# A change to a kernel

A Trainium2 kernel in Tile for eight cores. Each change is traced through the code before it is run; then its result is given, and at the end why.

## The inputs

From the reference program:

~~~python
D_MODEL = 2048
BATCH = 1
SEQ = 256
DEPTH = 1
N_META = 16
GRID_W = 64
ROW_WIN = 8
COL_WIN = 16
NA_HEAD_DIM = 64
NA_WIDTH = D_MODEL // 2
NA_HEADS = NA_WIDTH // NA_HEAD_DIM
SSM_WIDTH = D_MODEL // 2
SSM_GROUP = 16
SSM_GROUPS = SSM_WIDTH // SSM_GROUP
SSM_STATE = 64
DT_MIN = 1e-3
DT_MAX = 1e-1
D_FF = ((8 * D_MODEL // 3 + 255) // 256) * 256
CONV_W = 3
RMS_EPS = 1e-6
IN_SPLITS = [NA_WIDTH, 2 * NA_WIDTH, 3 * NA_WIDTH, 3 * NA_WIDTH + SSM_WIDTH,
             3 * NA_WIDTH + SSM_WIDTH + D_MODEL]
IN_COLS = 3 * NA_WIDTH + SSM_WIDTH + 2 * D_MODEL
kernel_name = "hybrid_natten_s5_convffn_encoder"
~~~

The reference program's inputs, by name, type and shape, before any split over the cores:

~~~text
x: bfloat16 [1, 256, 2048]
meta_tokens: bfloat16 [16, 2048]
norm1_g: bfloat16 [1, 2048]
w_in: bfloat16 [1, 2048, 8192]
na_rpb: bfloat16 [1, 16, 15, 31]
ssm_lam_re: bfloat16 [1, 2, 64, 64]
ssm_lam_im: bfloat16 [1, 2, 64, 64]
ssm_log_step: bfloat16 [1, 2, 64]
ssm_b_re: bfloat16 [1, 2, 64, 64, 16]
ssm_b_im: bfloat16 [1, 2, 64, 64, 16]
ssm_c_re: bfloat16 [1, 2, 64, 16, 64]
ssm_c_im: bfloat16 [1, 2, 64, 16, 64]
ssm_d: bfloat16 [1, 1024]
w_glu: bfloat16 [1, 1024, 1024]
w_proj_na: bfloat16 [1, 1024, 2048]
w_proj_ssm: bfloat16 [1, 1024, 2048]
w_out: bfloat16 [1, 2048, 2048]
norm2_g: bfloat16 [1, 2048]
w_up: bfloat16 [1, 2048, 11264]
conv_w: bfloat16 [1, 3, 5632]
conv_b: bfloat16 [1, 5632]
w_down: bfloat16 [1, 5632, 2048]
final_g: bfloat16 [2048]
~~~

## The kernel

This version passes the check below. Parts that the changes do not touch are left out, as marked.

~~~python
import math
from contextlib import ExitStack
import concourse.bass as bass
import concourse.tile as tile
from concourse import mybir
BF = mybir.dt.bfloat16
F32 = mybir.dt.float32
ACT = mybir.ActivationFunctionType
ALU = mybir.AluOpType
AX = mybir.AxisListType
ET = mybir.EngineType
D = 2048
L = 272
NM = 16
FFC = 704
EPS = 1e-6
NEG = -1e30
TC = 8
NCH = L // TC
TOK = [(0, NM), (NM, 128), (NM + 128, 128)]
C0 = 14
M2 = L - C0
TOK2 = [(0, 2), (2, 128), (130, 128)]
NP = 17
def input_shard_spec():
    s8 = ("core_a", "core_b", "hbm")
# ... lines 27 to 46 left out
def kernel(tc: tile.TileContext, ins: dict, outs: list) -> None:
    nc = tc.nc
    V, S, G, T, SP = nc.vector, nc.scalar, nc.gpsimd, nc.tensor, nc.sync
    RG = [list(range(8))]
    out2 = outs[0].rearrange("b l d -> (b l) d")
    pid = SP.partition_id()
    with (
        tc.sbuf_pool(name="sb", bufs=1) as sb,
        tc.tile_pool(name="ps", bufs=3, space=bass.MemoryType.PSUM) as psp,
    ):
        def ps(shape, dt=F32, name="pt", tag="P"):
            return psp.tile(shape, dt, name=name, tag=tag, bufs=2 if tag == "X" else 3)
        def tl(shape, dt, name, tag=None):
            return sb.tile(shape, dt, name=name, tag=tag or name)
        def after(dma, ins):
            tc.add_manual_dep(dma.ins, ins.ins.name,
                              mybir.DependencyInfo(mybir.DependencyClass.Sync, mybir.DependencyReason.DATA))
        yg = tl([128, 8, M2], BF, "yg")
        og = tl([128, 8, M2], BF, "og")
        zg = tl([128, 8, M2], BF, "zg")
        mg = [tl([128, 8, M2], BF, f"mg{i}") for i in range(2)]
        hg = [tl([128, 8, M2], BF, f"hg{i}") for i in range(2)]
        pg = tl([8, M2], F32, "pg")
        shared = [yg, og, zg, pg] + mg + hg
        with tc.collective(replica_groups=RG, shared_outs=[t[:] for t in shared], sems=len(shared)) as cc:
            slot = {id(t): s for t, s in zip(shared, cc.sems)}
            def gather(dst, src, pat):
                s = slot[id(dst)]
                inc = cc.remote_dma_broadcast_einops(dst[:], src, remote_sem=s, repeat=pat)
                trig_ = cc.last_trigger
                cc.wait_inc(s, inc, acquire=[dst[:]])
                return trig_
            manual = ExitStack()
# ... lines 80 to 92 left out
            xh = [tl([128, 2, 1024], BF, f"xh{i}") for i in range(2)]
            SP.dma_start(out=xm[:], in_=ins["meta_tokens"][:, :])
            for hf in range(2):
                SP.dma_start(out=xh[hf][:], in_=ins["x"][0, :, hf * 1024:(hf + 1) * 1024]
                             .rearrange("(t p) c -> p t c", p=128))
            def xsrc(c, f):
                if c == 0:
                    return xm[:, f * 128:(f + 1) * 128]
                return xh[f // 8][:, c - 1, (f % 8) * 128:(f % 8 + 1) * 128]
# ... lines 102 to 134 left out
            epsc = tl([128, 1], F32, "epsc")
            V.memset(epsc[:], EPS)
            onesf = tl([8, 128], F32, "onesf")
            V.memset(onesf[:], 1.0)
            isd = 1.0 / math.sqrt(D)
            wps_ = ps([128, 128], F32, "warm", tag="S")
# ... lines 141 to 160 left out
            def load_win(n, idx, cuts):
                t = tl([128, 16, 128], BF, "wi_" + n, tag=f"w4_{idx}")
                m = 16 // cuts
                for c in range(cuts):
                    SP.dma_start(out=t[:, c * m:(c + 1) * m, :],
                                 in_=w_in[c * m * 128:(c + 1) * m * 128, bass.ds(col[n], 128)]
                                 .rearrange("(t p) n -> p t n", p=128))
                wi[n] = t
# ... lines 169 to 189 left out
            wus = [None] * 8
            def load_wu(pieces, behind=None):
                for j, ah in pieces:
                    w, lo = (384, 0) if j < 4 else (320, 384)
                    kq = j % 4
                    if wus[j] is None:
                        wus[j] = tl([128, 2, 4, w], BF, f"wu{j}", tag=["xT", "xh0", "xh1", "hl", "fp", "gp", "wx", "hh"][j])
                    d_ = SP.dma_start(out=wus[j][:, ah],
                                      in_=w_up[kq * 512:(kq + 1) * 512, bass.ds(pid * FFC + ah * 5632 + lo, w)]
                                      .rearrange("(t p) n -> p t n", p=128))
                    if behind is not None:
                        after(d_, behind)
            def wup(k, ah, i):
                j, c = (k // 4, i) if i < 3 else (4 + k // 4, i - 3)
                return wus[j][:, ah, k % 4, c * 128:(c + 1) * 128]
            def rows_to_cols(vec, n, name):
                vps = ps([128, 96], BF, "vps", tag="S")
                T.transpose(vps[:, 0:n], vec[0:n, :], idb[0:n, 0:n])
                vf = tl([128, n], F32, name)
                V.tensor_copy(vf[:], vps[:, 0:n])
                return vf
# ... lines 211 to 230 left out
            NQ = 17 + NCH
# ... lines 232 to 235 left out
            MAGIC = 12582912.0
            TWO_PI = 6.283185
            phv = ph[:].rearrange("s d p k -> s (d p) k")
            trig, trc = [], []
            for nm, sh in [("sn", 0.0), ("cs", 0.25)]:
                rnd = tl([128, 8, NQ], F32, "rnd" + nm, tag="rnd")
                if sh:
                    V.tensor_scalar(out=phv, in0=phv, scalar1=sh, scalar2=None, op0=ALU.add)
                V.tensor_scalar(out=rnd[:], in0=phv, scalar1=MAGIC, scalar2=-MAGIC, op0=ALU.add, op1=ALU.add)
                V.tensor_tensor(out=rnd[:], in0=phv, in1=rnd[:], op=ALU.subtract)
                sc = -TWO_PI if nm == "sn" else TWO_PI
                t = tl([128, 8, 17], F32, nm)
                S.activation(out=t[:], in_=rnd[:, :, 0:17], func=ACT.Sin, scale=sc)
                trig.append(t)
                t = tl([128, 8, NCH], BF, nm + "c")
                S.activation(out=t[:], in_=rnd[:, :, 17:NQ], func=ACT.Sin, scale=sc)
                trc.append(t)
            sn, cs = trig
            snc, csc = trc
# ... lines 255 to 257 left out
            sqs = []
            def transposes(b):
                fs = range(3 * b, min(16, 3 * b + 3))
                xp = ps([128, 3, L], BF, "xp")
                for f in fs:
                    for c, (o, n) in enumerate(TOK):
                        T.transpose(xp[:, f - fs[0], o:o + n], xsrc(c, f), idb[0:n, 0:n])
                return xp, fs
            def evac(b, xp, fs):
                V.tensor_copy(xT[:, fs[0]:fs[-1] + 1, :], xp[:, 0:len(fs), :])
            def scaled(fs):
                for f in fs:
                    V.tensor_scalar(out=hh[:, f, :], in0=xT[:, f, :], scalar1=g1[:, f:f + 1],
                                    scalar2=None, op0=ALU.mult)
            def squares(b, fs):
                m = len(fs)
                sqx = tl([128, 3, L], BF, f"sqx{b}", tag=["pb0", "pb1", "tg0", "tg1", "tf0", "tf1"][b])
                sqs.append(sqx)
                x_ = xT[:, fs[0]:fs[0] + m, :]
                if b > 2:
                    S.activation(out=sqx[:, 0:m], in_=x_, func=ACT.Square)
                else:
                    G.tensor_tensor(out=sqx[:, 0:m], in0=x_, in1=x_, op=ALU.mult)
            pxf = tl([128, 2, 8, 8, 16], BF, "pxf")
            pxg = tl([128, 2, 8, 9, 16], BF, "pxg")
            def spread(px, lo, n, eng):
                for ri, x_ in enumerate((pr, pi)):
                    eng(px[:, ri], x_[:, :, lo:lo + n].unsqueeze(3).to_broadcast([128, 8, n, 16]))
            warm_ars = tl([128, 1], F32, "warm_ars")
            S.activation(out=warm_ars[:], in_=epsc[:], func=ACT.Abs_reciprocal_sqrt, bias=epsc[:])
            up_ = ps([128, L], tag="X")
            sums = ps([128, L], F32, "sums", tag="X")
            def u_mm(b):
                for f in range(3 * b, min(16, 3 * b + 3)):
                    T.matmul(up_[:], wi["u"][:, f, :], hh[:, f, :], start=(f == 0), stop=(f == 15))
            def sum_mm(b, first=False, last=False):
                m = min(16, 3 * b + 3) - 3 * b
                for f in range(m):
                    T.matmul(sums[:], onesb[:], sqs[b][:, f], start=(first and f == 0), stop=(last and f == m - 1))
            prev = None
            for b in range(6):
# ... lines 299 to 304 left out
                if b == 4:
                    sum_mm(0, first=True)
                if b == 5:
                    sum_mm(1)
                evac(b, *cur)
                if prev:
                    scaled(prev[1])
                prev = cur
                if b == 0:
                    msk = tl([128, 2], F32, "msk")
                    V.tensor_reduce(out=msk[:, 0:1], in_=idf[:].rearrange("s (a g c) -> s a g c", g=2, c=16)[:, :, 0, :],
                                    axis=AX.XY, op=ALU.add)
                    V.tensor_scalar(out=msk[:, 1:2], in0=msk[:, 0:1], scalar1=-1.0, scalar2=1.0, op0=ALU.mult, op1=ALU.add)
# ... lines 318 to 320 left out
                    V.tensor_tensor(out=pr[:], in0=magv, in1=cs[:], op=ALU.mult)
                    V.tensor_tensor(out=pi[:], in0=magv, in1=sn[:], op=ALU.mult)
                    spread(pxf, 0, 8, S.copy)
                squares(b, cur[1])
            scaled(prev[1])
            sum_mm(3)
            u_mm(4)
            sum_mm(2)
            sum_mm(4)
            u_mm(5)
            sum_mm(5, last=True)
# ... lines 332 to 339 left out
            for jj in range(4):
                G.tensor_copy(sel[:, jj, 96:128].rearrange("s (g c) -> s g c", g=2),
                              idb[:].rearrange("s (g k c) -> s g k c", g=2, k=4)[:, :, jj, :])
            spread(pxg, 8, 9, G.tensor_copy)
            l1 = tl([128, 2, 8], F32, "l1")
            for d in range(2):
                ix = 9 if d == 0 else 15
                V.tensor_scalar(out=l1[:, 0, 4 * d:4 * d + 4], in0=pr[:, 4 * d:4 * d + 4, ix], scalar1=-1.0, scalar2=None, op0=ALU.add)
                V.tensor_copy(l1[:, 1, 4 * d:4 * d + 4], pi[:, 4 * d:4 * d + 4, ix])
            den = tl([128, 8], F32, "den")
            t8 = tl([128, 8], F32, "t8")
            V.tensor_tensor(out=den[:], in0=lre, in1=lre, op=ALU.mult)
            V.tensor_tensor(out=t8[:], in0=lim, in1=lim, op=ALU.mult)
            V.tensor_tensor(out=den[:], in0=den[:], in1=t8[:], op=ALU.add)
            V.reciprocal(out=den[:], in_=den[:])
            ld = tl([128, 2, 8], F32, "ld")
            V.tensor_tensor(out=ld[:, 0], in0=lre, in1=den[:], op=ALU.mult)
            V.tensor_tensor(out=ld[:, 1], in0=lim, in1=den[:], op=ALU.mult)
            ka = tl([128, 2, 8], F32, "ka")
            kc = tl([128, 2, 8], F32, "kc")
            V.tensor_tensor(out=ka[:], in0=l1[:], in1=ld[:, 0:1].to_broadcast([128, 2, 8]), op=ALU.mult)
            V.tensor_tensor(out=kc[:], in0=l1[:], in1=ld[:, 1:2].to_broadcast([128, 2, 8]), op=ALU.mult)
            kr = tl([128, 8], F32, "kr")
            ki = tl([128, 8], F32, "ki")
            V.tensor_tensor(out=kr[:], in0=ka[:, 0], in1=kc[:, 1], op=ALU.subtract)
            V.tensor_tensor(out=ki[:], in0=ka[:, 1], in1=kc[:, 0], op=ALU.add)
            def low_pieces(f0):
                hx = tl([128, 2, L], F32, f"hx{f0}", tag=["ph", "rnd", "xh0", "xh1"][f0 // 2 % 4])
                for f in (f0, f0 + 1):
                    S.activation(out=hx[:, f - f0, :], in_=xT[:, f, :], func=ACT.Copy, scale=g1[:, f:f + 1])
                G.tensor_tensor(out=hl[:, f0:f0 + 2, :], in0=hx[:], in1=hh[:, f0:f0 + 2, :], op=ALU.subtract)
            def mms(p, w, r, start, stop, c0=0, ks=range(16)):
                for k in ks:
                    T.matmul(p[:], w(k), r[:, k, c0:L], start=(start and k == 0), stop=(stop and k == 15))
            def gate_mm(n, i, ks=range(16), p=None, tag="X"):
                if p is None:
                    p = ps([128, M2], tag=tag)
                mms(p, lambda k: gw[n, k // 8][:, k % 8, i * 128:(i + 1) * 128], hh, True, True, C0, ks)
                return p
            sg = {}
            def gate_in(n, i, p):
                gt = tl([128, M2], BF, f"gt{n}{i}")
                V.tensor_tensor(out=gt[:], in0=p[:], in1=r1b[:, C0:L], op=ALU.mult)
                S.activation(out=gt[:], in_=gt[:], func=ACT.Tanh, scale=0.5)
                sg[n, i] = gt
            def gate_out(n, i):
                sc = 0.5 if n == "gn" else 0.25
                V.tensor_scalar(out=sg[n, i][:], in0=sg[n, i][:], scalar1=sc, scalar2=sc, op0=ALU.mult, op1=ALU.add)
            low_pieces(0)
            r1b = tl([128, L], F32, "r1b")
            S.activation(out=r1b[:], in_=sums[:], func=ACT.Abs_reciprocal_sqrt, scale=1.0 / D, bias=epsc[:])
            bb = tl([128, 2, 8, 16], BF, "bb")
            b1 = tl([128, 2, 8, 16], F32, "b1")
# ... lines 393 to 396 left out
            V.tensor_tensor(out=bb[:, 0], in0=b1[:, 0], in1=b2[:, 1], op=ALU.add)
            V.tensor_tensor(out=bb[:, 1], in0=b2[:, 0], in1=b1[:, 1], op=ALU.subtract)
            r1t = tl([128, 3], F32, "r1t")
            rtp = ps([128, 4], F32, "rtp", tag="S")
            for c, (o, n) in enumerate(TOK):
                T.matmul(rtp[0:n, c:c + 1], r1b[0:1, o:o + n], onesf[0:1, 0:1], start=True, stop=True)
            vfd = rows_to_cols(vecd, 32, "vfd")
            g2 = vfd[:, 0:2]
            dgd = tl([128, 128], BF, "dgd")
            V.tensor_scalar(out=dgd[:], in0=idf[:], scalar1=vfd[:, 2:3], scalar2=None, op0=ALU.mult)
            low_pieces(2)
# ... lines 408 to 416 left out
            qp, kp = ps([128, L], name="qp"), ps([128, L], name="kp")
            mms(qp, lambda k: wi["q"][:, k, :], hh, True, False)
            def u4_copies(js):
                for p in range(4):
                    for jj in js:
                        o_, i_ = u4[32 * jj:32 * jj + 32, p, :], u[32 * p:32 * p + 32, jj::4]
                        (V.tensor_copy, S.copy, G.tensor_copy, G.tensor_copy)[jj](o_, i_)
            def products(px, n, nm, ri, terms):
                ts = []
                for q_, (x_, p_) in enumerate(terms):
                    t = tl([128, 8, n, 16], BF, f"{nm}{ri}{q_}", tag=f"{nm}{q_}")
                    V.tensor_tensor(out=t[:], in0=px[:, p_], in1=x_.unsqueeze(2).to_broadcast([128, 8, n, 16]), op=ALU.mult)
                    ts.append(t)
                return ts
# ... lines 431 to 433 left out
            def chunk_w(ri):
                ts = products(pxf, 8, "tf", ri, [(bb[:, 0], 0), (bb[:, 1], 1)] if ri == 0 else [(bb[:, 0], 1), (bb[:, 1], 0)])
                for g in range(2):
                    sl = slice(64 * g, 64 * g + 64)
                    V.tensor_tensor(out=fp[sl, ri, :, :, g, :], in0=ts[0][sl], in1=ts[1][sl],
                                    op=ALU.add if ri else ALU.subtract)
                for b8 in (2 * ri, 2 * ri + 1):
                    tp = ps([128, 8, 128], BF, "tp", tag="S")
                    for i in range(8):
                        ix = b8 * 8 + i
                        dp, j4 = (ix // 2) % 8, ix % 2
                        T.transpose(tp[:, i, :], fp[:, ri, dp, 4 * j4:4 * j4 + 4].rearrange("s j g c -> s (j g c)"), idb[:])
                    S.copy(out=wxv[:, b8 * 8:b8 * 8 + 8, :], in_=tp[:])
            low_pieces(4)
            chunk_w(0)
            u = tl([128, L], BF, "u")
            V.tensor_tensor(out=u[:], in0=up_[:], in1=r1b[:], op=ALU.mult)
            V.tensor_copy(r1t[0:NM, 0:1], rtp[0:NM, 0:1])
            V.tensor_copy(r1t[:, 1:3], rtp[:, 1:3])
            mms(kp, lambda k: wi["k"][:, k, :], hh, True, False)
            u4_copies([1])
            u4_copies([2, 3])
            low_pieces(6)
            low_pieces(8)
            chunk_w(1)
            u4_copies([0])
            vps_ = ps([128, L], name="vps_")
            mms(vps_, lambda k: wi["v"][:, k, :], hh, True, True)
            xps = [ps([128, 8, NCH], F32, f"xs{ri}", tag="S") for ri in range(2)]
            xsb = tl([128, 2, 8, NCH], BF, "xsb")
            def chunk_sum(ri):
                for dp in range(8):
                    for j4 in range(2):
                        T.matmul(xps[ri][:, dp, :], wx[:, ri, dp, j4, :], u4v[:, dp % 4, :, j4],
                                 start=(j4 == 0), stop=(j4 == 1))
                S.copy(out=xsb[:, ri], in_=xps[ri][:])
            chunk_sum(0)
            chunk_sum(1)
            vts = tl([128, L], BF, "vts", tag="pb1")
            S.copy(out=vts[:], in_=vps_[:])
            low_pieces(10)
            low_pieces(12)
            low_pieces(14)
            for ri in range(2):
# ... lines 478 to 490 left out
            for d in range(2):
                kps = ps([128, 9, 16], F32, "kps", tag="S")
                for p in range(4):
                    dp = d * 4 + p
                    for ri in range(2):
                        T.matmul(kps[32 * p:32 * p + 32, :, :],
                                 fp[:, ri, dp, 7 if d == 0 else 0].rearrange("s g c -> s (g c)"),
                                 gp[:, ri, dp].rearrange("s k c -> s (k c)"),
                                 start=(ri == 0), stop=(ri == 1), tile_position=(0, 32 * p))
                S.copy(out=kq_[:, d], in_=kps[:])
            gn0 = gate_mm("gn", 0)
            vt = tl([128, 3, 128], BF, "vt")
# ... lines 503 to 549 left out
            q = tl([128, L], F32, "q")
            V.scalar_tensor_tensor(out=q[:], in0=qp[:], scalar=0.125, in1=r1b[:], op0=ALU.mult, op1=ALU.mult)
            gate_in("gn", 0, gn0)
            kk = tl([128, L], F32, "kk")
# ... lines 554 to 559 left out
            def scores(i):
                h, qt = i // 2, i % 2
                hs = slice(64 * h, 64 * h + 64)
                qs = slice(NM + 128 * qt, NM + 128 * qt + 128)
                sp = ps([128, L], F32, "sp", tag="X" if i in (1, 2) else "S")
                T.matmul(sp[:], q[hs, qs], kk[hs, :], start=True, stop=False)
                T.matmul(sp[:, NM:L], idr[:], bt[:, h, 2 - 2 * qt:6 - 2 * qt, :].rearrange("s i c -> s (i c)"),
                         start=False, stop=True)
                sps[i] = sp
            def top(i):
                V.tensor_reduce(out=mx[:, i:i + 1], in_=sps[i][:], axis=AX.X, op=ALU.max, negate=True)
            def expo(i):
                pb = tl([128, L], BF, f"pb_{i}", tag=["pb0", "pb1", "zb", "xsb"][i])
                S.activation(out=pb[:], in_=sps[i][:], func=ACT.Exp, bias=mx[:, i:i + 1], accum_out=rs[:, i:i + 1])
                pbs[i] = pb
            def norm(i):
                V.reciprocal(out=rs[:, i:i + 1], in_=rs[:, i:i + 1])
                V.tensor_scalar(out=pbs[i][:], in0=pbs[i][:], scalar1=rs[:, i:i + 1], scalar2=None, op0=ALU.mult)
            def flip(i):
                h, qt = i // 2, i % 2
                if qt == 0:
                    tps[h] = ps([128, 3, 256], BF, "tpp")
                tp, tm = tps[h][:, 0:2], tps[h][0:NM, 2]
                pb = pbs[i]
                for kt in range(2):
                    T.transpose(tp[:, kt, 128 * qt:128 * qt + 128], pb[:, NM + 128 * kt:NM + 128 * kt + 128], idb[:])
                T.transpose(tm[:, 128 * qt:128 * qt + 128], pb[:, 0:NM], idb[:])
                if qt == 1:
                    V.tensor_copy(pt[:, h], tp)
                    S.copy(out=ptm[:, h], in_=tm)
# ... lines 590 to 629 left out
            gate_out("gn", 0)
# ... lines 631 to 635 left out
            gn1 = gate_mm("gn", 1, range(8), tag="P")
# ... lines 637 to 647 left out
            flip(1)
# ... lines 649 to 666 left out
            gate_mm("gn", 1, range(8, 16), gn1)
            gate_in("gn", 1, gn1)
# ... lines 669 to 684 left out
            gate_in("gs", 0, gate_mm("gs", 0))
            gate_in("gs", 1, gate_mm("gs", 1))
            gate_out("gn", 1)
            gate_out("gs", 0)
            gate_out("gs", 1)
            vfc = rows_to_cols(vecc, 32, "vfc")
            def cw(i, t, n=128):
                c = 5 * i + t if t < 5 else 20 + i
                return vfc[0:n, c:c + 1]
            mt_ = [tl([128, M2], F32, f"mt{i}") for i in range(2)]
            for i in range(2):
# ... lines 696 to 698 left out
                V.tensor_tensor(out=mt_[i][:], in0=yz[:], in1=sg["gs", i][:], op=ALU.mult)
            mxs = tl([128, 2, M2], BF, "mxs")
            for i in range(2):
# ... lines 702 to 705 left out
                V.tensor_tensor(out=t[:], in0=yn[:], in1=sg["gn", i][:], op=ALU.mult)
# ... lines 707 to 738 left out
            FO = [0, 1, 2, 3, 5, 4]
            wtl = tl([128, 16, 128], BF, "wtl", tag="xm")
            def up_w(i, half):
                if i == 5:
                    return lambda t: wtl[:, t]
                return lambda t: wup(t, half, i)
            def up_mm(p, sl, o_, j):
                for r in range(8):
                    T.matmul(p[:, 0:M2 - o_], sl(2 * r + j), hg[j][:, r, o_:M2], start=(j == 0 and r == 0),
                             stop=(j == 1 and r == 7))
            pa0, pg0 = ps([128, M2 - 1]), ps([128, M2 - 1], tag="X")
# ... lines 750 to 752 left out
            r2p = ps([128, M2], F32, "r2p", tag="S")
            T.matmul(r2p[:], onesf[:], pg[:], start=True, stop=True)
# ... lines 755 to 760 left out
        wd = [None] * 6
        wdv = ins["w_down"][0].rearrange("(r f) n -> f r n", f=FFC)
        def load_wd(pieces, behind):
            for i in pieces:
                n = 128 if i < 5 else 64
                t = tl([n, 8, 256], BF, f"wd{i}", tag=["w4_1", "w4_2", "w4_3", "w4_0", "tf0", "tf1"][i])
                after(SP.dma_start(out=t[:], in_=wdv[i * 128:i * 128 + n, :, :]), behind)
                wd[i] = t
        load_wd([0, 1, 2], i_p)
        ag = [tl([128 if i < 5 else 64, 8, 256], BF, f"ag{i}", tag=["yg", "og", "zg", "mg0", "mg1", "kb"][i]) for i in range(6)]
        fg = [tl([128, 8, 258], BF, f"fg{i}", tag=["pxf", "pxg"][i]) for i in range(2)]
        shared = ag + fg
        with tc.collective(replica_groups=RG, shared_outs=[t[:] for t in shared], sems=len(shared)) as cc:
            slot = {id(t): s for t, s in zip(shared, cc.sems)}
            for i in FO:
# ... lines 776 to 780 left out
                        pa, pgt = ps([128, M2 - 1]), ps([128, M2 - 1], tag="X")
# ... lines 782 to 788 left out
                    both = ps([128, M2 - 1], tag="X")
# ... lines 790 to 804 left out
                t_a = gather(ag[i], at[:], "R p f -> S p R f")
# ... lines 806 to 809 left out
            mo = tl([128, 2], F32, "mo")
            fpss = [ps([128, 256], F32, f"fps{tt}", tag="S") for tt in range(2)]
            with tc.manual_schedule(engines={ET.PE}):
# ... lines 813 to 817 left out
                for tt, i in [(0, i) for i in a_] + [(1, i) for i in a_[:2]] + [(0, z_)] + [(1, i) for i in a_[2:] + [z_]]:
                    n = 128 if i < 5 else 64
                    for r in range(8):
                        T.matmul(fpss[tt][:], ag[i][0:n, r, tt * 128:(tt + 1) * 128], wd[i][0:n, r, :],
                                 start=False, stop=(i == z_ and r == 7))
            for tt in range(2):
                fps = fpss[tt]
                fm = tl([128, 258], BF, f"fm{tt}", tag=f"mt{tt}")
                junk2 = tl([128, 256], BF, f"junk2{tt}", tag=f"mz{tt}")
                S.activation(out=junk2[:], in_=fps[:], func=ACT.Square, scale=isd,
                             accum_out=mo[:, tt:tt + 1])
                V.tensor_tensor(out=fm[:, 0:256], in0=fps[:], in1=gfb[:], op=ALU.mult)
                V.tensor_copy(fm[:, 256:257], mo[:, tt:tt + 1])
                V.tensor_tensor(out=fm[:, 257:258], in0=mo[:, tt:tt + 1], in1=fm[:, 256:257], op=ALU.subtract)
# ... lines 832 to 834 left out
                V.tensor_reduce(out=m3[:], in_=fg[tt][:, :, 256:258], axis=AX.XY, op=ALU.add)
                S.activation(out=r3[:], in_=m3[:], func=ACT.Abs_reciprocal_sqrt, bias=epsc[:])
                ot = tl([128, 8, 256], BF, f"ot{tt}", tag=f"w4_{4 + tt}")
                V.tensor_scalar(out=ot[:, 0:5], in0=fg[tt][:, 0:5, 0:256], scalar1=r3[:], scalar2=None, op0=ALU.mult)
                S.activation(out=ot[:, 5:8], in_=fg[tt][:, 5:8, 0:256], func=ACT.Copy, scale=r3[:])
# ... lines 840 to 843 left out
~~~

## The check

Each version is built for the chip and then run in the instruction-level simulator with its race detector on. The run must end, and the outputs must be finite and agree with the reference within bounds. A version can fail by a data race, a semaphore race, a deadlock, NaN or inf, wrong values, a read of memory that it has not written, or a refusal by the build. The simulator fills memory that was never written with NaN and refuses most reads of bytes that still belong to an earlier tile. Tile gives a tile its slot at its first write; tiles of one tag take their slots in the order in which the code first writes them, while other ready work may be reordered; a deadlock over slots is found when the kernel is built. The race detector takes semaphore waits and drains, with what follows from them, as order. Queue order serves between TensorE's matmuls and transposes, except in the row-tile case below; on another engine it does not order a compute instruction's write after an earlier compute instruction's read, whatever the distance. It also counts as data races, when nothing orders them, two engines on one PSUM bank and 32-partition quadrant, reads included; two matmuls from different row tiles of one tiling mode into one bank and quadrant; and two Pool instructions in which different Q7 cores both read or both write the same 16 partitions, the cores being counted from each operand's start partition. A wait on an engine's compute instruction covers its earlier compute instructions. Most reads of SBUF or PSUM bytes last written under another tensor's name are refused, padding included.

## Change 1, to the kernel above

~~~diff
--- before.py
+++ after.py
@@ -70,9 +70,9 @@
         shared = [yg, og, zg, pg] + mg + hg
         with tc.collective(replica_groups=RG, shared_outs=[t[:] for t in shared], sems=len(shared)) as cc:
             slot = {id(t): s for t, s in zip(shared, cc.sems)}
-            def gather(dst, src, pat):
+            def gather(dst, src, pat, **kw):
                 s = slot[id(dst)]
-                inc = cc.remote_dma_broadcast_einops(dst[:], src, remote_sem=s, repeat=pat)
+                inc = cc.remote_dma_broadcast_einops(dst[:], src, remote_sem=s, repeat=pat, **kw)
                 trig_ = cc.last_trigger
                 cc.wait_inc(s, inc, acquire=[dst[:]])
                 return trig_
@@ -92,6 +92,8 @@
             xm = tl([NM, D], BF, "xm")
             xh = [tl([128, 2, 1024], BF, f"xh{i}") for i in range(2)]
             SP.dma_start(out=xm[:], in_=ins["meta_tokens"][:, :])
+            xm8 = tl([128, 256], BF, "xm8")
+            SP.dma_start(out=xm8[:], in_=ins["meta_tokens"][:, :].rearrange("t (e f) -> (t e) f", e=8))
             for hf in range(2):
                 SP.dma_start(out=xh[hf][:], in_=ins["x"][0, :, hf * 1024:(hf + 1) * 1024]
                              .rearrange("(t p) c -> p t c", p=128))
@@ -134,7 +136,7 @@
             V.tensor_copy(idr[:].rearrange("p (r c) -> p r c", r=2), idb[:].rearrange("p (r c) -> p r c", r=2)[:, :, ::-1])
             epsc = tl([128, 1], F32, "epsc")
             V.memset(epsc[:], EPS)
-            onesf = tl([8, 128], F32, "onesf")
+            onesf = tl([128, 128], F32, "onesf")
             V.memset(onesf[:], 1.0)
             isd = 1.0 / math.sqrt(D)
             wps_ = ps([128, 128], F32, "warm", tag="S")
@@ -237,11 +239,28 @@
             TWO_PI = 6.283185
             phv = ph[:].rearrange("s d p k -> s (d p) k")
             trig, trc = [], []
+            ssq = tl([128, 5], F32, "ssq")
+            def square(i, x_):
+                junk = tl([128, 1024], BF, f"sqx{i}", tag=f"tf{i % 2}")
+                S.activation(out=junk[:, 0:x_.shape[-1]], in_=x_, func=ACT.Square, accum_out=ssq[:, i:i + 1])
+            den = tl([128, 8], F32, "den")
+            t8 = tl([128, 8], F32, "t8")
+            ld = tl([128, 2, 8], F32, "ld")
+            fill = iter([
+                lambda: V.tensor_tensor(out=den[:], in0=lre, in1=lre, op=ALU.mult),
+                lambda: V.tensor_tensor(out=t8[:], in0=lim, in1=lim, op=ALU.mult),
+                lambda: V.tensor_tensor(out=den[:], in0=den[:], in1=t8[:], op=ALU.add),
+                lambda: V.reciprocal(out=den[:], in_=den[:]),
+                lambda: V.tensor_tensor(out=ld[:, 0], in0=lre, in1=den[:], op=ALU.mult),
+                lambda: V.tensor_tensor(out=ld[:, 1], in0=lim, in1=den[:], op=ALU.mult)])
+            next(fill)()
             for nm, sh in [("sn", 0.0), ("cs", 0.25)]:
                 rnd = tl([128, 8, NQ], F32, "rnd" + nm, tag="rnd")
                 if sh:
                     V.tensor_scalar(out=phv, in0=phv, scalar1=sh, scalar2=None, op0=ALU.add)
+                next(fill)()
                 V.tensor_scalar(out=rnd[:], in0=phv, scalar1=MAGIC, scalar2=-MAGIC, op0=ALU.add, op1=ALU.add)
+                next(fill)()
                 V.tensor_tensor(out=rnd[:], in0=phv, in1=rnd[:], op=ALU.subtract)
                 sc = -TWO_PI if nm == "sn" else TWO_PI
                 t = tl([128, 8, 17], F32, nm)
@@ -250,12 +269,15 @@
                 t = tl([128, 8, NCH], BF, nm + "c")
                 S.activation(out=t[:], in_=rnd[:, :, 17:NQ], func=ACT.Sin, scale=sc)
                 trc.append(t)
+                if nm == "sn":
+                    square(0, xm8[:])
+                    square(1, xh[0][:, 0, :])
+            next(fill)()
             sn, cs = trig
             snc, csc = trc
             xT = tl([128, 16, L], BF, "xT")
             hh = tl([128, 16, L], BF, "hh")
             hl = tl([128, 16, L], BF, "hl")
-            sqs = []
             def transposes(b):
                 fs = range(3 * b, min(16, 3 * b + 3))
                 xp = ps([128, 3, L], BF, "xp")
@@ -269,15 +291,6 @@
                 for f in fs:
                     V.tensor_scalar(out=hh[:, f, :], in0=xT[:, f, :], scalar1=g1[:, f:f + 1],
                                     scalar2=None, op0=ALU.mult)
-            def squares(b, fs):
-                m = len(fs)
-                sqx = tl([128, 3, L], BF, f"sqx{b}", tag=["pb0", "pb1", "tg0", "tg1", "tf0", "tf1"][b])
-                sqs.append(sqx)
-                x_ = xT[:, fs[0]:fs[0] + m, :]
-                if b > 2:
-                    S.activation(out=sqx[:, 0:m], in_=x_, func=ACT.Square)
-                else:
-                    G.tensor_tensor(out=sqx[:, 0:m], in0=x_, in1=x_, op=ALU.mult)
             pxf = tl([128, 2, 8, 8, 16], BF, "pxf")
             pxg = tl([128, 2, 8, 9, 16], BF, "pxg")
             def spread(px, lo, n, eng):
@@ -285,15 +298,15 @@
                     eng(px[:, ri], x_[:, :, lo:lo + n].unsqueeze(3).to_broadcast([128, 8, n, 16]))
             warm_ars = tl([128, 1], F32, "warm_ars")
             S.activation(out=warm_ars[:], in_=epsc[:], func=ACT.Abs_reciprocal_sqrt, bias=epsc[:])
+            square(2, xh[0][:, 1, :])
+            square(3, xh[1][:, 0, :])
+            square(4, xh[1][:, 1, :])
             up_ = ps([128, L], tag="X")
             sums = ps([128, L], F32, "sums", tag="X")
+            s8 = tl([128, NM], F32, "s8")
             def u_mm(b):
                 for f in range(3 * b, min(16, 3 * b + 3)):
                     T.matmul(up_[:], wi["u"][:, f, :], hh[:, f, :], start=(f == 0), stop=(f == 15))
-            def sum_mm(b, first=False, last=False):
-                m = min(16, 3 * b + 3) - 3 * b
-                for f in range(m):
-                    T.matmul(sums[:], onesb[:], sqs[b][:, f], start=(first and f == 0), stop=(last and f == m - 1))
             prev = None
             for b in range(6):
                 cur = transposes(b)
@@ -302,15 +315,13 @@
                         T.matmul(wps_[:], wrm[:], wrm[:], start=True, stop=True)
                 else:
                     u_mm(b - 2)
-                if b == 4:
-                    sum_mm(0, first=True)
-                if b == 5:
-                    sum_mm(1)
                 evac(b, *cur)
                 if prev:
                     scaled(prev[1])
                 prev = cur
                 if b == 0:
+                    V.tensor_reduce(out=s8[:], in_=idf[:].rearrange("s (t e) -> s t e", e=8), axis=AX.X, op=ALU.add)
+                if b == 1:
                     msk = tl([128, 2], F32, "msk")
                     V.tensor_reduce(out=msk[:, 0:1], in_=idf[:].rearrange("s (a g c) -> s a g c", g=2, c=16)[:, :, 0, :],
                                     axis=AX.XY, op=ALU.add)
@@ -320,15 +331,32 @@
                     pi = tl([128, 8, 17], F32, "pi")
                     V.tensor_tensor(out=pr[:], in0=magv, in1=cs[:], op=ALU.mult)
                     V.tensor_tensor(out=pi[:], in0=magv, in1=sn[:], op=ALU.mult)
-                    spread(pxf, 0, 8, S.copy)
-                squares(b, cur[1])
+                    spread(pxf, 0, 8, G.tensor_copy)
+                if b == 2:
+                    l1 = tl([128, 2, 8], F32, "l1")
+                    for d in range(2):
+                        ix = 9 if d == 0 else 15
+                        V.tensor_scalar(out=l1[:, 0, 4 * d:4 * d + 4], in0=pr[:, 4 * d:4 * d + 4, ix], scalar1=-1.0, scalar2=None, op0=ALU.add)
+                        V.tensor_copy(l1[:, 1, 4 * d:4 * d + 4], pi[:, 4 * d:4 * d + 4, ix])
+                if b == 3:
+                    ka = tl([128, 2, 8], F32, "ka")
+                    kc = tl([128, 2, 8], F32, "kc")
+                    V.tensor_tensor(out=ka[:], in0=l1[:], in1=ld[:, 0:1].to_broadcast([128, 2, 8]), op=ALU.mult)
+                    V.tensor_tensor(out=kc[:], in0=l1[:], in1=ld[:, 1:2].to_broadcast([128, 2, 8]), op=ALU.mult)
+                    kr = tl([128, 8], F32, "kr")
+                    ki = tl([128, 8], F32, "ki")
+                    V.tensor_tensor(out=kr[:], in0=ka[:, 0], in1=kc[:, 1], op=ALU.subtract)
+                    V.tensor_tensor(out=ki[:], in0=ka[:, 1], in1=kc[:, 0], op=ALU.add)
             scaled(prev[1])
-            sum_mm(3)
+            ss2 = tl([128, 2], F32, "ss2")
+            V.tensor_tensor(out=ss2[:], in0=ssq[:, 1:3], in1=ssq[:, 3:5], op=ALU.add)
+            sdg = tl([128, L], F32, "sdg", tag="sqx_d")
+            V.tensor_scalar(out=sdg[:, 0:NM], in0=s8[:], scalar1=ssq[:, 0:1], scalar2=None, op0=ALU.mult)
+            for c in range(2):
+                V.tensor_scalar(out=sdg[:, NM + 128 * c:NM + 128 * c + 128], in0=idf[:], scalar1=ss2[:, c:c + 1],
+                                scalar2=None, op0=ALU.mult)
             u_mm(4)
-            sum_mm(2)
-            sum_mm(4)
             u_mm(5)
-            sum_mm(5, last=True)
             cm = tl([128, 2, 2, 2, 64], BF, "cm")
             for g in range(2):
                 S.activation(out=cm[:, :, :, g, :], in_=craw[:], func=ACT.Copy, scale=msk[:, g:g + 1])
@@ -341,32 +369,14 @@
                 G.tensor_copy(sel[:, jj, 96:128].rearrange("s (g c) -> s g c", g=2),
                               idb[:].rearrange("s (g k c) -> s g k c", g=2, k=4)[:, :, jj, :])
             spread(pxg, 8, 9, G.tensor_copy)
-            l1 = tl([128, 2, 8], F32, "l1")
-            for d in range(2):
-                ix = 9 if d == 0 else 15
-                V.tensor_scalar(out=l1[:, 0, 4 * d:4 * d + 4], in0=pr[:, 4 * d:4 * d + 4, ix], scalar1=-1.0, scalar2=None, op0=ALU.add)
-                V.tensor_copy(l1[:, 1, 4 * d:4 * d + 4], pi[:, 4 * d:4 * d + 4, ix])
-            den = tl([128, 8], F32, "den")
-            t8 = tl([128, 8], F32, "t8")
-            V.tensor_tensor(out=den[:], in0=lre, in1=lre, op=ALU.mult)
-            V.tensor_tensor(out=t8[:], in0=lim, in1=lim, op=ALU.mult)
-            V.tensor_tensor(out=den[:], in0=den[:], in1=t8[:], op=ALU.add)
-            V.reciprocal(out=den[:], in_=den[:])
-            ld = tl([128, 2, 8], F32, "ld")
-            V.tensor_tensor(out=ld[:, 0], in0=lre, in1=den[:], op=ALU.mult)
-            V.tensor_tensor(out=ld[:, 1], in0=lim, in1=den[:], op=ALU.mult)
-            ka = tl([128, 2, 8], F32, "ka")
-            kc = tl([128, 2, 8], F32, "kc")
-            V.tensor_tensor(out=ka[:], in0=l1[:], in1=ld[:, 0:1].to_broadcast([128, 2, 8]), op=ALU.mult)
-            V.tensor_tensor(out=kc[:], in0=l1[:], in1=ld[:, 1:2].to_broadcast([128, 2, 8]), op=ALU.mult)
-            kr = tl([128, 8], F32, "kr")
-            ki = tl([128, 8], F32, "ki")
-            V.tensor_tensor(out=kr[:], in0=ka[:, 0], in1=kc[:, 1], op=ALU.subtract)
-            V.tensor_tensor(out=ki[:], in0=ka[:, 1], in1=kc[:, 0], op=ALU.add)
-            def low_pieces(f0):
+            def low_pieces(f0, pool=False):
                 hx = tl([128, 2, L], F32, f"hx{f0}", tag=["ph", "rnd", "xh0", "xh1"][f0 // 2 % 4])
-                for f in (f0, f0 + 1):
-                    S.activation(out=hx[:, f - f0, :], in_=xT[:, f, :], func=ACT.Copy, scale=g1[:, f:f + 1])
+                if pool:
+                    G.tensor_tensor(out=hx[:], in0=xT[:, f0:f0 + 2, :], in1=g1[:, f0:f0 + 2].unsqueeze(2).to_broadcast([128, 2, L]),
+                                    op=ALU.mult)
+                else:
+                    for f in (f0, f0 + 1):
+                        S.activation(out=hx[:, f - f0, :], in_=xT[:, f, :], func=ACT.Copy, scale=g1[:, f:f + 1])
                 G.tensor_tensor(out=hl[:, f0:f0 + 2, :], in0=hx[:], in1=hh[:, f0:f0 + 2, :], op=ALU.subtract)
             def mms(p, w, r, start, stop, c0=0, ks=range(16)):
                 for k in ks:
@@ -386,8 +396,17 @@
                 sc = 0.5 if n == "gn" else 0.25
                 V.tensor_scalar(out=sg[n, i][:], in0=sg[n, i][:], scalar1=sc, scalar2=sc, op0=ALU.mult, op1=ALU.add)
             low_pieces(0)
+            low_pieces(2)
+            qp, kp = ps([128, L], name="qp"), ps([128, L], name="kp")
+            mms(qp, lambda k: wi["q"][:, k, :], hh, True, False)
+            T.matmul(sums[:], onesf[:], sdg[:], start=True, stop=True)
             r1b = tl([128, L], F32, "r1b")
             S.activation(out=r1b[:], in_=sums[:], func=ACT.Abs_reciprocal_sqrt, scale=1.0 / D, bias=epsc[:])
+            r1t = tl([128, 3], F32, "r1t")
+            rtp = ps([NM, 1], F32, "rtp", tag="S")
+            T.matmul(rtp[:], s8[:], ssq[:, 0:1], start=True, stop=True)
+            S.activation(out=r1t[0:NM, 0:1], in_=rtp[:], func=ACT.Abs_reciprocal_sqrt, scale=1.0 / D, bias=epsc[0:NM, :])
+            S.activation(out=r1t[:, 1:3], in_=ss2[:], func=ACT.Abs_reciprocal_sqrt, scale=1.0 / D, bias=epsc[:])
             bb = tl([128, 2, 8, 16], BF, "bb")
             b1 = tl([128, 2, 8, 16], F32, "b1")
             b2 = tl([128, 2, 8, 16], F32, "b2")
@@ -396,15 +415,6 @@
                                 in1=k_[:].unsqueeze(1).unsqueeze(3).to_broadcast([128, 2, 8, 16]), op=ALU.mult)
             V.tensor_tensor(out=bb[:, 0], in0=b1[:, 0], in1=b2[:, 1], op=ALU.add)
             V.tensor_tensor(out=bb[:, 1], in0=b2[:, 0], in1=b1[:, 1], op=ALU.subtract)
-            r1t = tl([128, 3], F32, "r1t")
-            rtp = ps([128, 4], F32, "rtp", tag="S")
-            for c, (o, n) in enumerate(TOK):
-                T.matmul(rtp[0:n, c:c + 1], r1b[0:1, o:o + n], onesf[0:1, 0:1], start=True, stop=True)
-            vfd = rows_to_cols(vecd, 32, "vfd")
-            g2 = vfd[:, 0:2]
-            dgd = tl([128, 128], BF, "dgd")
-            V.tensor_scalar(out=dgd[:], in0=idf[:], scalar1=vfd[:, 2:3], scalar2=None, op0=ALU.mult)
-            low_pieces(2)
             ct = tl([128, 2, 8, 16], BF, "ct")
             cps = ps([128, 4, 128], BF, "cps", tag="S")
             for ri in range(2):
@@ -414,8 +424,9 @@
                 sl = slice(64 * g, 64 * g + 64)
                 S.copy(ct[sl].rearrange("s r dp c -> s (r dp) c"),
                               cps[sl].rearrange("s rd (p g c) -> s (rd p) g c", g=2, c=16)[:, :, g, :])
-            qp, kp = ps([128, L], name="qp"), ps([128, L], name="kp")
-            mms(qp, lambda k: wi["q"][:, k, :], hh, True, False)
+            mms(kp, lambda k: wi["k"][:, k, :], hh, True, False)
+            low_pieces(4)
+            low_pieces(6, pool=True)
             def u4_copies(js):
                 for p in range(4):
                     for jj in js:
@@ -444,17 +455,17 @@
                         dp, j4 = (ix // 2) % 8, ix % 2
                         T.transpose(tp[:, i, :], fp[:, ri, dp, 4 * j4:4 * j4 + 4].rearrange("s j g c -> s (j g c)"), idb[:])
                     S.copy(out=wxv[:, b8 * 8:b8 * 8 + 8, :], in_=tp[:])
-            low_pieces(4)
             chunk_w(0)
             u = tl([128, L], BF, "u")
             V.tensor_tensor(out=u[:], in0=up_[:], in1=r1b[:], op=ALU.mult)
-            V.tensor_copy(r1t[0:NM, 0:1], rtp[0:NM, 0:1])
-            V.tensor_copy(r1t[:, 1:3], rtp[:, 1:3])
-            mms(kp, lambda k: wi["k"][:, k, :], hh, True, False)
+            vfd = rows_to_cols(vecd, 32, "vfd")
+            g2 = vfd[:, 0:2]
+            dgd = tl([128, 128], BF, "dgd")
+            V.tensor_scalar(out=dgd[:], in0=idf[:], scalar1=vfd[:, 2:3], scalar2=None, op0=ALU.mult)
             u4_copies([1])
             u4_copies([2, 3])
-            low_pieces(6)
             low_pieces(8)
+            low_pieces(10)
             chunk_w(1)
             u4_copies([0])
             vps_ = ps([128, L], name="vps_")
@@ -471,7 +482,6 @@
             chunk_sum(1)
             vts = tl([128, L], BF, "vts", tag="pb1")
             S.copy(out=vts[:], in_=vps_[:])
-            low_pieces(10)
             low_pieces(12)
             low_pieces(14)
             for ri in range(2):
@@ -498,7 +508,6 @@
                                  gp[:, ri, dp].rearrange("s k c -> s (k c)"),
                                  start=(ri == 0), stop=(ri == 1), tile_position=(0, 32 * p))
                 S.copy(out=kq_[:, d], in_=kps[:])
-            gn0 = gate_mm("gn", 0)
             vt = tl([128, 3, 128], BF, "vt")
             vtp = ps([128, 3, 128], BF, "vtp", tag="S")
             for c, (o, n) in enumerate(TOK):
@@ -549,7 +558,6 @@
             mms(kp, lambda k: wi["k"][:, k, :], hl, False, True)
             q = tl([128, L], F32, "q")
             V.scalar_tensor_tensor(out=q[:], in0=qp[:], scalar=0.125, in1=r1b[:], op0=ALU.mult, op1=ALU.mult)
-            gate_in("gn", 0, gn0)
             kk = tl([128, L], F32, "kk")
             V.tensor_tensor(out=kk[:], in0=kp[:], in1=r1b[:], op=ALU.mult)
             mx = tl([128, 5], F32, "mx")
@@ -627,13 +635,12 @@
             scores(1)
             scores(2)
             scores(3)
-            gate_out("gn", 0)
             top(0)
             top(1)
             top(2)
             top(3)
             expo(0)
-            gn1 = gate_mm("gn", 1, range(8), tag="P")
+            gn0 = gate_mm("gn", 0, tag="P")
             norm(0)
             expo(1)
             flip(0)
@@ -645,6 +652,7 @@
                 T.matmul(gl[:], wglu[:, r, :], yg[:, r, :], start=(r == 0), stop=(r == 7))
             norm(2)
             norm(3)
+            gate_in("gn", 0, gn0)
             flip(1)
             smp = ps([64, NM], F32, "smp", tag="S")
             for h in range(2):
@@ -664,8 +672,7 @@
             load_wu([(0, 0)], i_z)
             flip(2)
             flip(3)
-            gate_mm("gn", 1, range(8, 16), gn1)
-            gate_in("gn", 1, gn1)
+            gn1 = gate_mm("gn", 1, range(8))
             tmm = ps([NM, 64], BF, "tmm", tag="S")
             T.transpose(tmm[:], pm[:], idb[0:64, 0:64])
             pmt = tl([NM, 64], BF, "pmt")
@@ -682,23 +689,24 @@
             i_o = V.tensor_copy(o[:], op_[:, C0:L])
             t_o = gather(og, o[:], "R p f -> S p R f")
             load_wu([(0, 1), (3, 0)], i_o)
+            gate_mm("gn", 1, range(8, 16), gn1)
+            gate_in("gn", 1, gn1)
             gate_in("gs", 0, gate_mm("gs", 0))
             gate_in("gs", 1, gate_mm("gs", 1))
-            gate_out("gn", 1)
-            gate_out("gs", 0)
-            gate_out("gs", 1)
+            for n_ in ("gn", "gs"):
+                for i in range(2):
+                    gate_out(n_, i)
             vfc = rows_to_cols(vecc, 32, "vfc")
             def cw(i, t, n=128):
                 c = 5 * i + t if t < 5 else 20 + i
                 return vfc[0:n, c:c + 1]
             mt_ = [tl([128, M2], F32, f"mt{i}") for i in range(2)]
+            mxs = tl([128, 2, M2], BF, "mxs")
             for i in range(2):
                 yz = ps([128, M2])
                 for r in range(8):
                     T.matmul(yz[:], wps[:, r, i * 128:(i + 1) * 128], zg[:, r, :], start=(r == 0), stop=(r == 7))
                 V.tensor_tensor(out=mt_[i][:], in0=yz[:], in1=sg["gs", i][:], op=ALU.mult)
-            mxs = tl([128, 2, M2], BF, "mxs")
-            for i in range(2):
                 yn = ps([128, M2])
                 for r in range(8):
                     T.matmul(yn[:], wpn[:, r, i * 128:(i + 1) * 128], og[:, r, :], start=(r == 0), stop=(r == 7))
@@ -751,7 +759,7 @@
             up_mm(pg0, up_w(0, 1), 2, 0)
             up_mm(pa0, up_w(0, 0), 1, 1)
             r2p = ps([128, M2], F32, "r2p", tag="S")
-            T.matmul(r2p[:], onesf[:], pg[:], start=True, stop=True)
+            T.matmul(r2p[:], onesf[0:8, :], pg[:], start=True, stop=True)
             r2b = tl([128, M2], F32, "r2b")
             S.activation(out=r2b[:], in_=r2p[:], func=ACT.Abs_reciprocal_sqrt, bias=epsc[:])
             up_mm(pg0, up_w(0, 1), 2, 1)
@@ -762,12 +770,16 @@
         wdv = ins["w_down"][0].rearrange("(r f) n -> f r n", f=FFC)
         def load_wd(pieces, behind):
             for i in pieces:
-                n = 128 if i < 5 else 64
-                t = tl([n, 8, 256], BF, f"wd{i}", tag=["w4_1", "w4_2", "w4_3", "w4_0", "tf0", "tf1"][i])
-                after(SP.dma_start(out=t[:], in_=wdv[i * 128:i * 128 + n, :, :]), behind)
+                t = tl([128, 8 if i < 5 else 4, 256], BF, f"wd{i}", tag=["w4_1", "w4_2", "w4_3", "w4_0", "tf0", "tf1"][i])
+                if i < 5:
+                    after(SP.dma_start(out=t[:], in_=wdv[i * 128:i * 128 + 128, :, :]), behind)
+                else:
+                    for r in range(8):
+                        after(SP.dma_start(out=t[16 * r:16 * r + 16], in_=wdv[640:704, r, :].rearrange("(a b) n -> b a n", b=16)),
+                              behind)
                 wd[i] = t
         load_wd([0, 1, 2], i_p)
-        ag = [tl([128 if i < 5 else 64, 8, 256], BF, f"ag{i}", tag=["yg", "og", "zg", "mg0", "mg1", "kb"][i]) for i in range(6)]
+        ag = [tl([128, 8 if i < 5 else 4, 256], BF, f"ag{i}", tag=["yg", "og", "zg", "mg0", "mg1", "kb"][i]) for i in range(6)]
         fg = [tl([128, 8, 258], BF, f"fg{i}", tag=["pxf", "pxg"][i]) for i in range(2)]
         shared = ag + fg
         with tc.collective(replica_groups=RG, shared_outs=[t[:] for t in shared], sems=len(shared)) as cc:
@@ -802,12 +814,14 @@
                 S.activation(out=cv[:], in_=cv[:], func=ACT.Gelu_apprx_tanh)
                 at = tl([n, 256], BF, f"at{i}", tag=["q", "kk", "r1b", "gtgs0", "gtgn0", "gtgn1"][i])
                 i_a = V.tensor_tensor(out=at[:], in0=cv[:], in1=gv[:], op=ALU.mult)
-                t_a = gather(ag[i], at[:], "R p f -> S p R f")
+                if i < 5:
+                    gather(ag[i], at[:], "R p f -> S p R f")
+                else:
+                    gather(ag[i], at[:], "R (a b) f -> S (R b) a f", sizes={"a": 4})
                 if i < 2:
                     load_wd([[3, 4], [5]][i], i_a)
             S.activation(out=warm_ars[:], in_=epsc[:], func=ACT.Abs_reciprocal_sqrt, bias=epsc[:])
             manual.close()
-            mo = tl([128, 2], F32, "mo")
             fpss = [ps([128, 256], F32, f"fps{tt}", tag="S") for tt in range(2)]
             with tc.manual_schedule(engines={ET.PE}):
                 for tt in range(2):
@@ -816,23 +830,20 @@
                                  start=(j == 0), stop=False)
                 a_, z_ = FO[:-1], FO[-1]
                 for tt, i in [(0, i) for i in a_] + [(1, i) for i in a_[:2]] + [(0, z_)] + [(1, i) for i in a_[2:] + [z_]]:
-                    n = 128 if i < 5 else 64
-                    for r in range(8):
-                        T.matmul(fpss[tt][:], ag[i][0:n, r, tt * 128:(tt + 1) * 128], wd[i][0:n, r, :],
+                    for r in range(8 if i < 5 else 4):
+                        T.matmul(fpss[tt][:], ag[i][:, r, tt * 128:(tt + 1) * 128], wd[i][:, r, :],
                                  start=False, stop=(i == z_ and r == 7))
             for tt in range(2):
                 fps = fpss[tt]
                 fm = tl([128, 258], BF, f"fm{tt}", tag=f"mt{tt}")
                 junk2 = tl([128, 256], BF, f"junk2{tt}", tag=f"mz{tt}")
                 S.activation(out=junk2[:], in_=fps[:], func=ACT.Square, scale=isd,
-                             accum_out=mo[:, tt:tt + 1])
+                             accum_out=fm[:, 256:258].bitcast(F32))
                 V.tensor_tensor(out=fm[:, 0:256], in0=fps[:], in1=gfb[:], op=ALU.mult)
-                V.tensor_copy(fm[:, 256:257], mo[:, tt:tt + 1])
-                V.tensor_tensor(out=fm[:, 257:258], in0=mo[:, tt:tt + 1], in1=fm[:, 256:257], op=ALU.subtract)
                 gather(fg[tt], fm[:], "R p f -> S p R f")
                 m3 = tl([128, 1], F32, f"m3{tt}")
                 r3 = tl([128, 1], F32, f"r3{tt}")
-                V.tensor_reduce(out=m3[:], in_=fg[tt][:, :, 256:258], axis=AX.XY, op=ALU.add)
+                V.tensor_reduce(out=m3[:], in_=fg[tt][:].rearrange("p r n -> p (r n)").bitcast(F32)[:, 128::129], axis=AX.X, op=ALU.add)
                 S.activation(out=r3[:], in_=m3[:], func=ACT.Abs_reciprocal_sqrt, bias=epsc[:])
                 ot = tl([128, 8, 256], BF, f"ot{tt}", tag=f"w4_{4 + tt}")
                 V.tensor_scalar(out=ot[:, 0:5], in0=fg[tt][:, 0:5, 0:256], scalar1=r3[:], scalar2=None, op0=ALU.mult)
~~~

### Trace

1. The diff, in order.
 - `gather` passes `**kw` to the broadcast call.
 - `xm8` [128,256] BF is added and loaded from `meta_tokens`.
 - `onesf` goes from 8 to 128 partitions.
 - `ssq`, `square` (junk in tags tf0/tf1) and `fill` (six V operations) are added; `den`, `t8`, `ld` move up.
 - `sqs`, `squares`, `sum_mm` go; `s8`, `ss2`, `sdg` come in.
 - `msk`/`pr`/`pi` move to b=1, `l1` to b=2, `ka`..`ki` to b=3; `spread(pxf)` moves to Pool.
 - `low_pieces` gains a Pool form; `qp`, `kp`, `sums`, `r1t`, `rtp`, `vfd`, `dgd` move.
 - Gate gn0 goes to tag P and later; gn1 goes to tag X, split around the `o` gather; the yz and yn loops merge.
 - `r2p` uses `onesf[0:8, :]`.
 - `wd5` and `ag5` become [128,4,256], with a new gather pattern and a four-trip matmul.
 - `mo` goes; `fm[:, 256:258].bitcast(F32)` takes the accumulator, and the final reduce reads a float32 view.

2. `xm8`: `"t (e f) -> (t e) f", e=8` on [16,2048] gives [128,256], with partition 8t+e holding columns 256e to 256e+255 of token t. `square(0, xm8[:])` leaves a partial sum for each partition in `ssq[:, 0]`. `s8[p,t]` sums `idf[p, 8t:8t+8]`, which is 1 exactly when p//8 = t. Partition 0 gives t=0, 67 gives t=8, 127 gives t=15. `s8*ssq[:,0]` under an all-ones lhsT therefore puts each meta token's total in columns 0..15 of every partition. The values are right.

3. Main tokens: squares 1..4 take (xh0, chunk 0), (xh0, chunk 1), (xh1, chunk 0), (xh1, chunk 1). `ss2 = ssq[:, 1:3] + ssq[:, 3:5]` gives 1+3 for chunk 0 and 2+4 for chunk 1. Each chunk pairs its two column halves. `sdg` columns 16..143 and 144..271 are diagonals, so all 272 columns are written before `T.matmul(sums[:], onesf[:], sdg[:], ...)`. Output 272*4 = 1088 B fits one 2 KiB bank.

4. Is every `ssq` column initialised? Each `accum_out` writes its own column on ScalarE. Does it need a zeroed start? The old `mo` was allocated and used as an accumulator output with no printed memset between, so the call overwrites. All five precede `ss2`, `sdg` and `rtp` in the code. No unwritten read results.

5. Junk tiles: `sqx0..4` alternate tf0, tf1, tf0, tf1, tf0 at 1024*2 = 2048 B, equal to a `tf` product tile (8*8*16*2). Nobody reads them, so each slot passes on after its one write. Products and `wd4`/`wd5` follow in code order. `square(1)` waits only for an SP load that does not depend on ScalarE, so no cycle forms.

6. `fill`: one call before the loop, two in each of two trips, one after: 1+4+1 = 6 lambdas. Their order is lre², lim², sum, reciprocal, ld0, ld1. The definitions of `lre` and `lim` are left out. `ka` at b=3 reads `l1` from b=2 and the finished `ld`; `l1` reads `pr` and `pi` from b=1. Producers come first throughout.

7. `r1t`: `rtp[16,1] = s8.T @ ssq[:, 0:1]` is the per-token total on partitions 0..15, and `bias=epsc[0:NM, :]` has matching shape. `r1t[:, 1:3]` comes from `ss2` with the same scale and bias. Rows 16..127 of column 0 stay unwritten, as under the removed copies to `r1t[0:NM, 0:1]`; meta-token rows number only 16. `rtp` has its own bank and is released sooner than before.

8. Can TensorE and ScalarE block each other? TensorE runs qp, sums, rtp, cps, kp, tp; ScalarE runs low_pieces(0), (2), `r1b`, `r1t`, the ct copies, low_pieces(4), the tp copies. Each ScalarE read of PSUM follows a TensorE write that needs nothing later from ScalarE. In tag P, qp, kp and vps_ take slots after the three last xp tiles are evacuated. No cycle.

9. `low_pieces(6, pool=True)`: operands are SBUF and all start at partition 0, so core k keeps its own 16 partitions between the product and the subtract. `g1` is broadcast along the free dimension. Tags still go ph, rnd, xh0, xh1 in f0 order, and the squares and transposes of `xh` precede hx4 and hx6. GpSimd may not touch PSUM, and here it does not; `spread(pxf, ..., G.tensor_copy)` reads SBUF `pr` and `pi`.

10. `vfd`, `g2` and `dgd` now follow `chunk_w(0)`. The printed lines up to there use `g1`, `bb` and `pxf`, none of them. The early `vfd` bank in tag S goes away, which relaxes the three slots.

11. Gates: gn0 takes the place in P that gn1 had and is freed by `gate_in("gn", 0, gn0)` before `flip(1)`. Two `tpp` tiles plus gn0 is three slots at most from these lines. In X the printed order is up_, sums, sp1, sp2, gn1, gs0, gs1; sp1 and sp2 go after `expo`. gn1 holds one of two while its k=0..7 and k=8..15 halves run, start at 0 and stop at 15. Hidden X users could share only the other slot, and gs0 comes after gn1 ends. All four `sg` tiles are finished before the merged loop, and P alternates yz0, yn0, yz1, yn1.

12. `ag5`/`wd5`: wd5 partition 16r+b, slot a, holds row 640+16a+b of rank r; `"R (a b) f -> S (R b) a f"` with a=4 puts channel 16a+b of rank R at partition 16R+b, slot a. r=0 fills 0..15, r=3 fills 48..63, r=7 fills 112..127, so all 128 are written. The contraction agrees. `z_` is 4, with eight trips, so `r == 7` still sets stop although i=5 has four.

13. Does that gather step partitions in a non-leading dim? The Trainium skill's DMA page warns that such an SBUF pattern mis-addresses when sent as one DMA. Splitting partitions (a b) into partition b and free a has this form, and may carry the hazard if the call lowers to such a DMA. The call's body is not printed and its `sizes` argument names a explicitly. This stays an open risk, not a shown fault.

14. `fm[:, 256:258].bitcast(F32)` is one float32 at byte 512, aligned, in SBUF. The final view has 8*258/2 = 1032 words; `128::129` gives 128, 257, ..., 1031, eight values, each word 128 of its rank's row. `m3` is the sum of eight exact float32 partials. Could the low half look like a bf16 NaN? Some patterns may, but the gather has no cast, and arithmetic reads only columns 0:256 as bf16. Only a finiteness check on raw copies would object, and no printed line shows one.

15. `onesf[0:8, :]` matches `pg` on 8 partitions. The space change is about +1088 (`sdg`) +512 (`xm8`) and a few small tiles, against smaller pb0/pb1 slots.

16. Forecast: the arithmetic, slots and order close. The riskiest new access is the `ag5` gather, which the index match of `wd5` in step 12 closes for values, while its lowering stays unseen; the raw float32 in a bf16 row is second. A pass is expected, with wrong values or a refusal at that gather as the likeliest miss.

Verdict before the run: it passes the check (chance of passing: 70 in 100).

### Result

The version produced NaN or inf.

~~~text
concourse.bass_interp.WorkerFailure: Worker process crashed during simulation: 5 (exit code 1), 6 (exit code 1), 8 (exit code 1)
Worker 5 raised bass_rust.NonfiniteError: fm0_1648 has 2 nan elements, 0.006056201550387597%
(The other workers' errors are in this exception's `raised`, and on stderr.)
~~~

## Trying a fix

Step 14 named this pattern and dismissed it. Worker 5's `fm0_1648` has 128*258 = 33024 BF16 elements; 2 NaN are 0.006056 %, so low halves from `fm[:, 256:258].bitcast(F32)` are read as BF16. The sum needs two finite BF16 terms; the reduce must add those. No other send carries raw words.

~~~diff
--- before.py
+++ after.py
@@ -823,4 +823,5 @@
             S.activation(out=warm_ars[:], in_=epsc[:], func=ACT.Abs_reciprocal_sqrt, bias=epsc[:])
             manual.close()
+            mo = tl([128, 2], F32, "mo")
             fpss = [ps([128, 256], F32, f"fps{tt}", tag="S") for tt in range(2)]
             with tc.manual_schedule(engines={ET.PE}):
@@ -839,10 +840,12 @@
                 junk2 = tl([128, 256], BF, f"junk2{tt}", tag=f"mz{tt}")
                 S.activation(out=junk2[:], in_=fps[:], func=ACT.Square, scale=isd,
-                             accum_out=fm[:, 256:258].bitcast(F32))
+                             accum_out=mo[:, tt:tt + 1])
                 V.tensor_tensor(out=fm[:, 0:256], in0=fps[:], in1=gfb[:], op=ALU.mult)
+                V.tensor_copy(fm[:, 256:257], mo[:, tt:tt + 1])
+                V.tensor_tensor(out=fm[:, 257:258], in0=mo[:, tt:tt + 1], in1=fm[:, 256:257], op=ALU.subtract)
                 gather(fg[tt], fm[:], "R p f -> S p R f")
                 m3 = tl([128, 1], F32, f"m3{tt}")
                 r3 = tl([128, 1], F32, f"r3{tt}")
-                V.tensor_reduce(out=m3[:], in_=fg[tt][:].rearrange("p r n -> p (r n)").bitcast(F32)[:, 128::129], axis=AX.X, op=ALU.add)
+                V.tensor_reduce(out=m3[:], in_=fg[tt][:, :, 256:258], axis=AX.XY, op=ALU.add)
                 S.activation(out=r3[:], in_=m3[:], func=ACT.Abs_reciprocal_sqrt, bias=epsc[:])
                 ot = tl([128, 8, 256], BF, f"ot{tt}", tag=f"w4_{4 + tt}")
~~~

Columns 256 and 257 become a rounded value and its remainder, both finite, and the restored reduce adds sixteen BF16 terms into `m3`. `mo` holds 8 bytes a partition, and these lines ran in the passing kernel. The run had reached `fm0`, so the `ag5` gather was built and executed. A race, or wrong values from the new `ag5` layout, could still have been hidden by the stop. Chance of passing: 88 in 100.

The patched version passed the check.

The run confirms that the NaN came from the raw sum; the patched version was not run on a chip. The patch cures it, in `fm1` too, and gives up removing `mo` and sending the exact float32. "The sum needs two finite BF16 terms" is too strong: by the same reasoning a tile typed float32 would serve. "No other send carries raw words" holds for printed sends; those into `yg`, `zg`, `pg`, `mg` and `hg` are left out.

## Why change 1 failed

The rule comes from the check's own list, where NaN or inf fails a version, and from the message, which counts elements in the dtype of the view that is read, here the gather's `fm[:]`, which has no bitcast and so is bf16. Before the change, `V.tensor_copy(fm[:, 256:257], mo[:, tt:tt + 1])` and the subtract stored two genuine bf16 values there.

On a chip only the checker objects: the gather has equal dtypes, so it copies bits, arithmetic reads only columns 0:256 as bf16, and the sum is read as float32 (not run).

The trace in hindsight. Step 14 reached the place and let it go. It granted that some patterns may look like NaN and closed with "no printed line shows one", though the check's failure list names NaN or inf separately from wrong values.

It also left the odds uncounted. For arbitrary bits about one low half in 258 is a bf16 NaN: all eight exponent bits are one and the fraction is not zero. Two tiles of 128 rows on eight cores give about eight such patterns, so a hit was nearly certain. The removed copy and subtract into columns 256 and 257 were the clue.

Step 16 therefore ranked the wrong risk first. The `ag5` gather left open in step 13 also stands in the patched version, which passed in the simulator; that settles nothing about the chip. Step 14's counts of 1032 words and eight strided values hold.

To carry over. When a change stores float32 bits inside a tile declared bf16, check whether any access takes those columns in the declared type, even a plain copy, and count how many halves could look like NaN; storing a bf16 high part and a bf16 remainder, or declaring the tile float32 and bitcasting its bf16 part, avoids that here.
